# A change to a kernel

A Trainium2 kernel in raw Bass. Each change is traced through the code before it is run; then its result is given, and at the end why.

## The inputs

From the reference program:

~~~python
D_MODEL = 1024
BATCH = 1
SEQ = 1024
DEPTH = 1
DEC_BATCH = 8
DEC_SEQ = 8
PAST_LEN = 2048
PAGE_SIZE = 128
HEAD_DIM = 64
N_ATT_HEADS = 12
ATT_WIDTH = N_ATT_HEADS * HEAD_DIM
CONV_WIDTH = D_MODEL - ATT_WIDTH
MIX_WIDTH = ATT_WIDTH + CONV_WIDTH
CONV_K = 31
DILATED_BRANCHES = ((128, 1), (512, 4), (2048, 16))
MAX_WINDOW = 2048
N_BUCKETS = 32
MAX_EXACT = N_BUCKETS // 2
MAX_DISTANCE = 2048
N_MEM = 256
X_HEADS = 4
X_HEAD_DIM = D_MODEL // X_HEADS
D_FF = -(-(8 * D_MODEL) // (3 * 256)) * 256
EPS = 1e-6
ATT_SCALE = HEAD_DIM ** -0.5
X_SCALE = X_HEAD_DIM ** -0.5
kernel_name = 'hybrid_dilated_conformer_decoder_step'
_drawn_inputs = setup_inputs
def setup_inputs(seed: int = 0) -> dict:
    key = jax.random.key(seed)
    ks = jax.random.split(key, 32)
    f32 = jnp.float32
    buf_len = min(MAX_WINDOW, PAST_LEN)
    def nrm(k, shape, scale=1.0):
        return jax.random.normal(k, shape, f32) * scale
    def gain(k, shape):
        return 1.0 + 0.05 * jax.random.normal(k, shape, f32)
    return {
        'x_prompt': nrm(ks[0], (BATCH, SEQ, D_MODEL)),
        'x_sample': nrm(ks[1], (DEC_BATCH, DEC_SEQ, D_MODEL)),
        'mem_prompt': nrm(ks[2], (BATCH, N_MEM, D_MODEL)),
        'cache_win_k': nrm(ks[3], (DEPTH, DEC_BATCH, buf_len, N_ATT_HEADS, HEAD_DIM)),
        'cache_win_v': nrm(ks[4], (DEPTH, DEC_BATCH, buf_len, N_ATT_HEADS, HEAD_DIM)),
        'cache_conv': nrm(ks[5], (DEPTH, DEC_BATCH, CONV_K - 1, CONV_WIDTH), 0.5),
        'cache_mem_k': nrm(ks[6], (DEPTH, DEC_BATCH, N_MEM, X_HEADS, X_HEAD_DIM)),
        'cache_mem_v': nrm(ks[7], (DEPTH, DEC_BATCH, N_MEM, X_HEADS, X_HEAD_DIM)),
        'rpb_table': nrm(ks[8], (N_BUCKETS, N_ATT_HEADS), 0.5),
        'norm_mix_g': gain(ks[9], (DEPTH, D_MODEL)),
        'w_in': nrm(ks[10], (DEPTH, D_MODEL, 3 * ATT_WIDTH + 2 * CONV_WIDTH), D_MODEL ** -0.5),
        'conv_w': nrm(ks[11], (DEPTH, CONV_K, CONV_WIDTH), CONV_K ** -0.5),
        'conv_b': nrm(ks[12], (DEPTH, CONV_WIDTH), 0.02),
        'conv_ln_g': gain(ks[13], (DEPTH, CONV_WIDTH)),
        'conv_ln_b': nrm(ks[14], (DEPTH, CONV_WIDTH), 0.02),
        'w_out': nrm(ks[15], (DEPTH, MIX_WIDTH, D_MODEL), MIX_WIDTH ** -0.5),
        'norm_x_g': gain(ks[16], (DEPTH, D_MODEL)),
        'norm_mem_g': gain(ks[17], (DEPTH, D_MODEL)),
        'w_xq': nrm(ks[18], (DEPTH, D_MODEL, X_HEADS * X_HEAD_DIM), D_MODEL ** -0.5),
        'w_xk': nrm(ks[19], (DEPTH, D_MODEL, X_HEADS * X_HEAD_DIM), D_MODEL ** -0.5),
        'w_xv': nrm(ks[20], (DEPTH, D_MODEL, X_HEADS * X_HEAD_DIM), D_MODEL ** -0.5),
        'w_xo': nrm(ks[21], (DEPTH, X_HEADS * X_HEAD_DIM, D_MODEL), (X_HEADS * X_HEAD_DIM) ** -0.5),
        'norm_ffn_g': gain(ks[22], (DEPTH, D_MODEL)),
        'w_ffn_gate': nrm(ks[23], (DEPTH, D_MODEL, D_FF), D_MODEL ** -0.5),
        'w_ffn_up': nrm(ks[24], (DEPTH, D_MODEL, D_FF), D_MODEL ** -0.5),
        'w_ffn_down': nrm(ks[25], (DEPTH, D_FF, D_MODEL), D_FF ** -0.5),
        'norm_final_g': gain(ks[26], (D_MODEL,)),
    }
def setup_inputs(seed=0):
    import zlib
    import numpy as np
    out = dict(_drawn_inputs(seed))
    spreads = {}
    factors = {'conv_b': 4.631, 'conv_ln_g': 2.787, 'conv_ln_b': 8.0, 'norm_x_g': 8.0}
    for name, (base, spread) in spreads.items():
        noise = np.random.default_rng([zlib.crc32(name.encode()), seed]).standard_normal(out[name].shape)
        drawn = base * np.exp(spread * noise) if base else spread * noise
        out[name] = __import__('jax').numpy.asarray(drawn.astype(out[name].dtype))
    for name, factor in factors.items():
        out[name] = (out[name] * factor).astype(out[name].dtype)
    return out
~~~

## The kernel

This version passes the check below. Parts that the changes do not touch are left out, as marked.

~~~python
import math
from contextlib import ExitStack
import numpy as np
import concourse.bass as bass
from concourse import mybir
F32 = mybir.dt.float32
F32R = mybir.dt.float32r
ALU = mybir.AluOpType
ACT = mybir.ActivationFunctionType
AX = mybir.AxisListType
P = 128
D = 1024
KC = D // P
TP = 1024
NB, NI = 8, 8
TS = NB * NI
# ... lines 17 to 21 left out
HD, NH = 64, 12
AW = HD * NH
CW = D - AW
PAIRS = NH // 2
TAPS, HIST = 31, 30
BUF = 2048
# ... lines 28 to 35 left out
GL = ZERO + BUF + 16
STRIP = TP + 8
FAR, NEAR = 6, 4
KT = FAR + NEAR
NEAR0 = BUF - NEAR * P
FFT = FC // 2
def bucket_starts():
    def bucket(n):
        return n if n < 16 else min(31, 16 + int(math.log(n / 16) / math.log(128) * 16))
    return [next(n for n in range(BUF + 1) if bucket(n) >= b) for b in range(32)] + [BUF + 8]
# ... lines 46 to 50 left out
def layer_step(nc, A):
    ctx = ExitStack()
    with ctx:
        def sem(name):
            return ctx.enter_context(nc.semaphore(name))
# ... lines 56 to 68 left out
        q_blk = sb("q_blk", [P, PAIRS, NB, 32])
        ks_nat = sb("ks_nat", [TS, AW])
        vs_nat = sb("vs_nat", [P, AW])
        q_T = [xT[:, c, 0:TP] for c in range(PAIRS)]
        y_conv = xT[:, PAIRS:KC, :]
# ... lines 74 to 89 left out
        f_tab = sb("f_tab", [NH, BUF + 8], where=s0)
# ... lines 91 to 96 left out
        k_T = [sb(f"k_T{c}", [P, T], where=s_kv) for c in range(PAIRS)]
        v_nat = [sb(f"v_nat{c}", [P, QT, P], where=s_kv) for c in range(PAIRS)]
# ... lines 99 to 102 left out
        u_s = sb("u_s", [P, 2, NB, HIST + NI + 1], where=s1)
# ... lines 104 to 114 left out
        vn = sb("vn", [P, 4, KT, P], where=s2)
        srow = sb("srow", [P, KT * P + TS], where=s2)
        d_row = sb("d_row", [P, KT * P], where=s2)
        d_new = sb("d_new", [P, 2, TS], where=s2)
        pT_s = sb("pT_s", [P, KT + 1, P], where=s2)
# ... lines 120 to 130 left out
        d_strip = sb("d_strip", [P, BUF + NI], where=s2)
# ... lines 132 to 182 left out
        tools_f = norm_tools(s4, "f")
        act_hi = sb("act_hi", [P, 2, T], F32R, s4)
        act_lo = sb("act_lo", [P, 2, T], F32R, s4)
        gated = sb("gated", [P, 2, T], where=s4)
        f_th = sb("f_th", [P, T], where=s4)
        f_in = sb("f_in", [P, T], where=s4)
        factor = tools_f["tmp"][0]
        s4.close()
        s3.close()
        s5 = ExitStack()
        y_nat = [sb(f"y_nat{i}", [P, D], where=s5) for i in range(QT + 1)]
        s5.close()
        N_OUT = FIRST_QKV + 3 * PAIRS
        N_MEM = N_OUT + KC
        N_XQ = N_MEM + 2 * KC
        N_XO = N_XQ + KC
        N_FFN = N_XO + KC
        N_SLICES = N_FFN + 6 * FFT
        w_loaded = [sem(f"w_loaded{i}") for i in range(2)]
        w_ready = [sem(f"w_ready{i}") for i in range(2)]
        w_hi_done = sem("w_hi_done")
        w_used = [sem(f"w_used{i}") for i in range(2)]
        vec_loaded = sem("vec_loaded")
        vec_turned = sem("vec_turned")
        tab_loaded = sem("tab_loaded")
        tab_step = sem("tab_step")
        tab_stored = sem("tab_stored")
        gmix_loaded = sem("gmix_loaded")
        x_in = [sem(f"x_in{t}") for t in range(QT + 1)]
        x_loaded = [sem(f"x_loaded{i}") for i in range(3)]
        x_scaled = sem("x_scaled")
        x_rms = sem("x_rms")
        x_turned = sem("x_turned")
        hi_done = sem("hi_done")
        lo_done = sem("lo_done")
        tick = sem("tick")
        pool_step = sem("pool_step")
        s1a_over = sem("s1a_over")
        glu_ready = sem("glu_ready")
        a_done = sem("a_done")
        t_done = sem("t_done")
        dve_step = sem("dve_step")
        u_done = sem("u_done")
        cc_loaded = sem("cc_loaded")
        un_done = sem("un_done")
        qkv_ready = sem("qkv_ready")
        qkv_done = sem("qkv_done")
        kv_turned = sem("kv_turned")
        kv_done = sem("kv_done")
        v_out = sem("v_out")
        k_out = sem("k_out")
        conv_done = sem("conv_done")
        stored = sem("stored")
        ln_sums = sem("ln_sums")
        ln_act = sem("ln_act")
        ln_step = sem("ln_step")
# ... lines 239 to 244 stand in the diff
        sc_free = sem("sc_free")
        nm_ready = sem("nm_ready")
        ex_done = sem("ex_done")
        rr_done = sem("rr_done")
        t_full = [sem(f"t_full{i}") for i in range(3)]
        t_free = [sem(f"t_free{i}") for i in range(3)]
        st_ready = sem("st_ready")
        sr_done = sem("sr_done")
        snm_done = sem("snm_done")
        sx_done = sem("sx_done")
        srr_done = sem("srr_done")
        xr_turned = sem("xr_turned")
        xr_done = [sem(f"xr_done{i}") for i in range(2)]
        r_ready = sem("r_ready")
        r_added = sem("r_added")
        r_squared = sem("r_squared")
        r_summed = sem("r_summed")
        n_sum = sem("n_sum")
        n_rms = sem("n_rms")
        n_rinv = sem("n_rinv")
        n_diag = sem("n_diag")
        n_bc = sem("n_bc")
        n_tmp = sem("n_tmp")
        n_hi = sem("n_hi")
        n_lo = sem("n_lo")
        m_in = sem("m_in")
        m_step = sem("m_step")
        m_turned = sem("m_turned")
        m_hi_done = sem("m_hi_done")
        m_lo_done = sem("m_lo_done")
        m_read = sem("m_read")
        mw_hi = sem("mw_hi")
        m_kv_turned = sem("m_kv_turned")
        m_kv_done = sem("m_kv_done")
        mk_out = sem("mk_out")
        xq_ready = sem("xq_ready")
        xq_done = sem("xq_done")
        xs_ready = sem("xs_ready")
        xmx_done = sem("xmx_done")
        xe_done = sem("xe_done")
        xn_done = sem("xn_done")
        xt_turned = sem("xt_turned")
        xt_done = sem("xt_done")
        xv_ready = sem("xv_ready")
        xv_hi = sem("xv_hi")
        xv_lo = sem("xv_lo")
        c_in = [sem(f"c_in{i}") for i in range(4)]
        cq_ready = sem("cq_ready")
        ct_turned = [sem(f"ct_turned{i}") for i in range(2)]
        ct_done = [sem(f"ct_done{i}") for i in range(2)]
        cs_ready = sem("cs_ready")
        c_act = sem("c_act")
        c_dve = sem("c_dve")
        c_turned = sem("c_turned")
        co_ready = sem("co_ready")
        co_done = [sem(f"co_done{i}") for i in range(2)]
# ... lines 301 to 303 left out
        def own_head(h):
            return bank[h // 2][:, 256 * (h % 2):256 * (h % 2) + 256]\
                .rearrange("p (c b r) -> p c b r", c=2, b=4)[:, :, :, NI * h:NI * h + NI]
# ... lines 307 to 320 left out
        def proj_products(slot, rhs_hi, rhs_lo, groups, banks, chunks=KC):
            out = []
            for g, (t0, n) in enumerate(groups):
# ... lines 324 to 337 left out
        QKV = range(FIRST_QKV, FIRST_QKV + 3 * PAIRS)
# ... lines 339 to 349 left out
        STEPS, UNITS = 4 * PAIRS, 2 * PAIRS
# ... lines 351 to 391 left out
        def _(sp_):
# ... lines 393 to 428 left out
            sp_.dma_start(A["out_conv_s"][:, 0:HIST - NI, :], A["cache_conv3"][:, NI:HIST, :])\
# ... lines 430 to 442 left out
            sp_.dma_start(A["out_conv_s"][:, HIST - NI:HIST, :], us_nat[:, :]).then_inc(stored, 16)
# ... lines 444 to 451 left out
            third = (BUF - NI) // 3
            def keep_rows(b, of_values, part):
                src, dst = kept[of_values]
                row0 = b * BUF + part * third
                sp_.dma_start(dst[bass.ds(row0, third), :], src[bass.ds(row0 + NI, third), :]).then_inc(stored, 16)
            def store_v(c):
                sp_.wait_ge(kv_done, 6 * c + 6)
                sp_.dma_start(A["out_pv"].rearrange("(t p) c -> p t c", p=P)[:, :, c * P:(c + 1) * P],
                              v_nat[c][:, :, :]).then_inc(v_out, 16)
            def store_k(c):
                sp_.wait_ge(kv_done, 6 * c + 3)
# ... lines 463 to 465 left out
            for n in range(FIRST_QKV + 3, FIRST_QKV + 3 * PAIRS):
# ... lines 467 to 479 left out
            def load_sample_strip(c):
                for b in range(4):
                    for hh in range(2):
                        row = 32 * b + NI * hh
                        sp_.dma_start(d_strip[row:row + NI, :],
                                      bass.AP(tensor=A["g_scratch"].tensor, offset=(2 * c + hh) * GL + ZERO - 7,
                                              ap=[[1, NI], [1, BUF + NI]])).then_inc(d_loaded, 16)
            def load_far(rows, into, u, f0, f1, arrived):
                c, e = divmod(u, 2)
                cols = slice(c * P, (c + 1) * P)
                for b in range(4):
                    row0 = (4 * e + b) * BUF
                    groups = rows[row0:row0 + NEAR0, cols].rearrange("(g r) c -> g r c", r=16)
                    sp_.dma_start(into[0:96, b, 0:f1 - f0, :], groups[:, f0:f1, :]).then_inc(arrived, 16)
                groups = rows[4 * e * BUF:(4 * e + 4) * BUF, cols].rearrange("(b g r) c -> g b r c", b=4, r=16)
                for f in range(f0, f1):
                    g0 = 32 * (f // 2)
                    sp_.dma_start(into[96:P, :, f - f0, :], groups[g0:g0 + 32, :, 6 + f % 2, :]).then_inc(arrived, 16)
            def near_tiles(src, row0, t0, t1, c):
                return src[row0 + NEAR0 + t0 * P:row0 + NEAR0 + t1 * P, c * P:(c + 1) * P]\
                    .rearrange("(t p) c -> p t c", p=P)
            def load_keys(u, j):
                c, e = divmod(u, 2)
                buf, arrived = kb[(3 * u + j) % 2], kn_in[(3 * u + j) % 2]
                if j < 2:
                    load_far(ck_rows, buf, u, 4 * j, 4 + 2 * j, arrived)
                if j:
                    for b in range(4):
                        at, t0 = (2, 0) if j == 1 else (0, 2)
                        sp_.dma_start(buf[:, b, at:at + 2, :], near_tiles(ck_rows, (4 * e + b) * BUF, t0, t0 + 2, c))\
                           .then_inc(arrived, 16)
            def load_values(u):
                c, e = divmod(u, 2)
                load_far(cv_rows, vn, u, 0, FAR, vn_in)
                for b in range(4):
                    row0 = (4 * e + b) * BUF
                    sp_.dma_start(vn[:, b, FAR:KT, :], near_tiles(cv_rows, row0, 0, NEAR, c)).then_inc(vn_in, 16)
            def keys_turned(u, j):
                f = FILL[f"K{j}", u, 1 if j == 2 else 3]
                sp_.wait_ge(t_full[f % 3], f // 3 + 1)
            store_v(4)
            sp_.wait_ge(ln_step, 22)
            load_strips(0)
            sp_.wait_ge(d_made, 1)
            load_sample_strip(0)
            store_k(5)
            sp_.wait_ge(k_out, 96)
            load_keys(0, 0)
            sp_.wait_ge(kv_turned, 36)
            load_keys(0, 1)
            slot, use = weight_turn(N_OUT - 1)
            sp_.wait_ge(w_used[slot], use)
            load_values(0)
            store_v(5)
            for b in range(NB):
                sp_.dma_start(A["out_sk"][b, BUF - NI:BUF, :], ks_nat[b * NI:(b + 1) * NI, :]).then_inc(stored, 16)
                sp_.dma_start(A["out_sv"][b, BUF - NI:BUF, :], vs_nat[b * NI:(b + 1) * NI, :]).then_inc(stored, 16)
            for u in range(UNITS):
                keys_turned(u, 0)
                load_keys(u, 2)
                if u < UNITS - 1:
                    keys_turned(u, 1)
# ... lines 542 to 547 stand in the diff
                    if u % 2:
                        sp_.wait_ge(sc_free, 12 * (u + 1))
                        load_strips(u // 2 + 1)
                if u:
                    f = FILL["OS", u - 1, 0]
                    sp_.wait_ge(t_full[f % 3], f // 3 + 1)
                    load_values(u)
            for b in range(3):
                sp_.wait_ge(t_free[b], FILLS[b])
            sp_.dma_start(tools_x["tmp"][1][:, 0:D], A["norm_mem_g"].partition_broadcast(P)).then_inc(m_in, 16)
            for t in range(QT + 1):
                if t >= 6:
                    sp_.wait_ge(xr_turned, 2 * (t - 5))
                rows, src = (P, x_p[t * P:(t + 1) * P, :]) if t < QT else (TS, x_s)
                sp_.dma_start(xr_slot[t % 6][0:rows, :], src).then_inc(x_loaded[t // 3], 16)
            for t in range(2):
                sp_.wait_ge(xr_turned, 2 * (t + 7))
                sp_.dma_start(mn[:, t, :], A["mem_prompt"][t * P:(t + 1) * P, :]).then_inc(m_in, 16)
            def load_w_at(n, i, per, src):
                slot, use = weight_turn(n, i, per)
                hold(w_ready[slot], use - 1)
                sp_.dma_start(w_raw[slot][:, :].rearrange("p (k c) -> p k c", c=P), src)\
                   .then_inc(w_loaded[slot], 16)
            with sp_.Fori(1, KC // 2) as i:
                for c in range(2):
                    load_w_at(N_OUT + c, i, 2, A["w_out"][:, bass.ds((2 * i + c) * P, P)]
                              .rearrange("(k p) c -> p k c", p=P))
            def load_mem_w(i):
                for c, name in enumerate(("w_xk", "w_xv")):
                    load_w_at(N_MEM + c, i, 2, A[name][:, bass.ts(i, P)].rearrange("(k p) c -> p k c", p=P))
            for c, name in enumerate(("w_xk", "w_xv")):
                load_w(N_MEM + c, w_cols(A[name], 0))
            with sp_.Fori(1, KC) as i:
                load_mem_w(i)
            with sp_.Fori(0, KC // 2) as i:
                for c in range(2):
                    load_w_at(N_XQ + c, i, 2, A["w_xq"][:, bass.ds((2 * i + c) * P, P)]
                              .rearrange("(k p) c -> p k c", p=P))
            sp_.wait_ge(m_kv_done, 2 * KC + 2)
            sp_.dma_start(A["out_mv"].rearrange("(t p) c -> p t c", p=P), mv_nat[:, :, :]).then_inc(stored, 16)
            for c in range(2):
                load_w(N_XO + c, w_cols(A["w_xo"], c * P))
            for n in range(2 * NB):
                name, b = (("cache_mem_k", n) if n < NB else ("cache_mem_v", n - NB))
                if n < 4:
                    sp_.wait_ge(xs_ready, QT * (n + 1))
                elif n < NB + 4:
                    sp_.wait_ge(ct_turned[1], 2 * (n - 3))
                else:
                    sp_.wait_ge(co_ready, 2 * (n - NB - 3))
                sp_.dma_start(c_kv[n % 4][:, :, :], A[name][b, :, :].rearrange("(t p) c -> p t c", p=P))\
                   .then_inc(c_in[n % 4], 16)
            with sp_.Fori(1, KC // 2) as i:
                for c in range(2):
                    load_w_at(N_XO + c, i, 2, A["w_xo"][:, bass.ds((2 * i + c) * P, P)]
                              .rearrange("(k p) c -> p k c", p=P))
# ... lines 604 to 609 left out
                                  .rearrange("(k p) c -> p k c", p=P))
                        if batch is not None and k < 3:
                            keep_rows(batch, of_values, k)
            def load_down(n, i):
                for k in range(2):
                    if i is None:
                        src = A["w_ffn_down"][(FC - 2) * P:FC * P, k * 512:(k + 1) * 512]
                        slot, use = weight_turn(n + k)
                        sp_.wait_ge(w_ready[slot], use - 1)
                    else:
                        src = A["w_ffn_down"][bass.ds(i * (2 * P), 2 * P), k * 512:(k + 1) * 512]
                        slot, use = weight_turn(n + k, i, 6)
                        hold(w_ready[slot], use - 1)
                    sp_.dma_start(w_raw[slot][:, :].rearrange("p (k c) -> p k c", c=512),
                                  src.rearrange("(k p) c -> p k c", p=P)).then_inc(w_loaded[slot], 16)
            load_gate_up(N_FFN, None)
            with sp_.Fori(0, NB // 2) as i:
                for e in range(2):
                    load_gate_up(N_FFN + 4, 2 * i + e, i + NB // 2, e)
                    load_down(N_FFN + 8, 2 * i + e)
            with sp_.Fori(NB, FFT - 1) as i:
                load_gate_up(N_FFN + 4, i)
                load_down(N_FFN + 8, i)
            load_down(N_FFN + 6 * FFT - 2, None)
            for t in range(QT + 1):
                sp_.wait_ge(y_done[0], t + 1)
                sp_.wait_ge(y_done[1], t + 1)
                rows, dst = (P, A["out_yp"][t * P:(t + 1) * P, :]) if t < QT else (TS, A["out_ys"])
                sp_.dma_start(dst, y_nat[t][0:rows, :]).then_inc(stored, 16)
            sp_.wait_ge(mk_out, 16 * KC)
            sp_.wait_ge(v_out, 96)
            sp_.wait_ge(k_out, 96)
            sp_.wait_ge(stored, 16 * (3 + 2 * NB + 1 + 6 * NB + QT + 1))
        @block.gpsimd
        def _(pool):
            pool.memset(ident[:, :], 0.0).then_inc(pool_step, 1)
            pool.memset(ones[:, :], 1.0).then_inc(pool_step, 1)
            pool.memset(eps[:, :], EPS).then_inc(pool_step, 1)
            pool.memset(vec_nat[:, :], 0.0).then_inc(pool_step, 1)
            pool.wait_ge(pool_step, 1)
            pool.affine_select(out=ident[:, :], in_=ident[:, :], compare_op=ALU.not_equal, fill=1.0, base=0,
                               pattern=[[-1, P]], channel_multiplier=1).then_inc(pool_step, 1)
            pool.memset(q_blk[:, :, :, :], 0.0).then_inc(pool_step, 1)
            def split(slot, use, first=False, behind=0):
                pool.wait_ge(w_loaded[slot], 16 * use)
                if not first:
                    pool.wait_ge(w_used[slot], use - 1)
                    pool.sem_inc(tick, 1)
                pool.tensor_copy(w_hi[slot][:, :], w_raw[slot][:, :]).then_inc(w_hi_done, 1)
                pool.wait_ge(w_hi_done, 2 * use + (slot - 1 - behind))
                pool.tensor_tensor(w_lo[slot][:, :], w_raw[slot][:, :], w_hi[slot][:, :].bitcast(F32),
                                   ALU.subtract).then_inc(w_ready[slot], 1)
            for slot in range(2):
                split(slot, 1, True)
            with pool.Fori(2, N_OUT // 2 + 1) as use:
                for slot in range(2):
# ... lines 666 to 671 stand in the diff
            with pool.Fori(N_MEM // 2 + 1, N_XQ // 2 + 1) as use:
                for slot in range(2):
                    pool.wait_ge(mw_hi, 2 * use + (slot - 1 - N_MEM))
                    pool.tensor_tensor(w_lo[slot][:, :], w_raw[slot][:, :], w_hi[slot][:, :].bitcast(F32),
                                       ALU.subtract).then_inc(w_ready[slot], 1)
            with pool.Fori(N_XQ // 2 + 1, N_SLICES // 2 + 1) as use:
                for slot in range(2):
                    split(slot, use, behind=2 * KC)
        @block.tensor
        def _(pe):
            pe.wait_ge(pool_step, 5)
            def turn_x(t):
                rows = P if t < QT else TS
                pe.wait_ge(x_scaled, 2 * t + 2)
                for j in range(2):
                    if t >= 2:
                        pe.wait_ge(lo_done, 2 * (t - 2) + j + 1)
                    for i in range(4):
                        k = 4 * j + i
                        last = pe.transpose(bank[4 + 2 * (t % 2) + j][:, i * P:i * P + rows],
                                            x_nat[t][0:rows, k * P:(k + 1) * P], ident[0:rows, 0:rows])
                    last.then_inc(x_turned, 1)
            for t in range(3):
                turn_x(t)
            for e, (n, g) in enumerate(GLU):
                slot, use = weight_turn(n)
                pe.wait_ge(w_ready[slot], use)
                if n < 2:
                    t0, w = GROUPS[g]
                    pe.wait_ge(lo_done, 2 * ((t0 + w - 1) // P + 1))
                if e >= 4:
                    pe.wait_ge(*glu_out(e - 4))
                products = proj_products(slot, h_hi, h_lo, GROUPS[g:g + 1], bank[e % 4:e % 4 + 1])
                for third in range(3):
                    for _, out, w, r, start, stop in products[8 * third:8 * third + 8]:
                        last = pe.matmul(out, w, r, start=start, stop=stop)
                    if third == 2:
                        last.then_inc(*((glu_ready, 1) if g < 2 else (w_used[slot], 1)))
                    if (e, third) in TURN_AFTER:
                        turn_x(TURN_AFTER[e, third])
                if e == 3:
                    pe.wait_ge(vec_loaded, 16 * 7)
                    pe.wait_ge(lo_done, 2 * QT)
                    for c in range(2):
                        pe.transpose(bank[7][:, 64 * c:64 * c + 35], vec_nat[:, c * P:(c + 1) * P], ident[0:35, 0:35])
                    pe.transpose(bank[7][:, 128:152], gain_nat[:, :], ident[0:24, 0:24]).then_inc(vec_turned, 1)
                    pe.wait_ge(cc_loaded, 32)
                    for k in range(2):
                        for c in range(2):
                            last = pe.transpose(bank[6][:, 120 * (2 * k + c):120 * (2 * k + c) + 120],
                                                cc_nat[:, k, c * P:(c + 1) * P], ident[0:120, 0:120])
                    last.then_inc(vec_turned, 1)
            def turn_kv(c, which, j):
                r = 6 * c + 3 * which + j
                src, (t0, t1) = (v_T if which else k_T[c]), TURNS[j]
                out = bank[6 + r % 2]
# ... lines 728 to 730 left out
                else:
                    pe.wait_ge(kv_done, r - 1)
# ... lines 733 to 745 left out
            for n in QKV:
# ... lines 747 to 749 left out
                for g, out, w, r, start, stop in proj_products(slot, h_hi, h_lo, GROUPS, banks):
# ... lines 751 to 771 left out
                    if n == SUM_TILE and g < 2:
                        if g == 0:
                            pe.wait_ge(kv_done, 2 * (n - FIRST_QKV))
# ... lines 775 to 780 left out
                    if n == SQ_TILE and g < 2:
                        if g == 0:
                            pe.wait_ge(kv_done, 2 * (n - FIRST_QKV))
# ... lines 784 to 808 left out
            def sample_scores(u, j):
                c, e = divmod(u, 2)
                emptied(f"K{j}", u, 2 if j == 2 else 4)
                if 3 * u + j:
                    pe.wait_ge(sr_done, 3 * u + j)
                else:
                    pe.wait_ge(kv_done, 36)
# ... lines 816 to 859 left out
            def turn_sample_p(u):
                pe.wait_ge(sx_done, u + 1)
                for i, (t0, t1) in enumerate(NEW_TILES):
                    out, full = fill("PS", u, i)
                    for t in range(t0, t1):
                        n = P if t < KT else TS
                        last = pe.transpose(out[0:n, (t - t0) * P:(t - t0 + 1) * P], srow[:, t * P:t * P + n], ident[:, :])
                    last.then_inc(full, 1)
            def sample_values(u):
# ... lines 869 to 872 left out
                for t in range(KT + 1):
                    for b in range(4):
                        keys = vn[:, b, t, :] if t < KT else vs_nat[:, c * P:(c + 1) * P]
                        last = pe.matmul(out[32 * b:32 * b + 32, 0:P], pT_s[:, t, 32 * b:32 * b + 32], keys,
                                         start=t == 0, stop=t == KT)
# ... lines 878 to 882 left out
            pe.wait_ge(qkv_done, 9 * PAIRS)
            pe.wait_ge(kv_done, 6 * PAIRS)
# ... lines 885 to 923 left out
            def project_stream(n0, turns, step, rhs, banks, groups, free, ready, free_per, base=0):
                prods = [proj_products(s, *rhs, groups, banks[s]) for s in range(2)]
                ng = len(groups)
# ... lines 927 to 1148 left out
        def _(act):
# ... lines 1150 to 1182 left out
            def read_kv(c, which, j):
# ... lines 1184 to 1196 left out
                last.then_inc(kv_done, 1)
# ... lines 1198 to 1240 left out
            def turned_sample_p(u):
                for i, (t0, t1) in enumerate(NEW_TILES):
                    src, free = filled("PS", u, i)
                    full = min(t1, KT)
                    last = act.activation(pT_s[:, t0:full, :], src[:, 0:(full - t0) * P]
                                          .rearrange("p (t n) -> p t n", n=P), ACT.Copy)
                    if t1 > KT:
                        last = act.activation(pT_s[0:TS, KT, :], src[0:TS, (KT - t0) * P:(KT - t0 + 1) * P], ACT.Copy)
# ... lines 1249 to 1431 left out
        def _(dve):
# ... lines 1433 to 1437 left out
            dve.memset(u_p[:, :, :], 0.0).then_inc(dve_step, 1)
            dve.memset(u_s[:, :, :, :], 0.0).then_inc(dve_step, 1)
# ... lines 1440 to 1460 left out
            dve.tensor_copy(conv_vec[:, :, :], bank[7][:, 0:128].rearrange("p (c j) -> p c j", c=2)[:, :, 0:35])\
               .then_inc(dve_step, 1)
            dve.tensor_copy(gains[:, :], bank[7][:, 128:152]).then_inc(dve_step, 1)
            dve.wait_ge(dve_step, 4)
            dve.wait_ge(vec_turned, 2)
            dve.wait_ge(dve_step, 2)
# ... lines 1467 to 1471 left out
            last.then_inc(dve_step, 1)
# ... lines 1473 to 1500 left out
            for c in range(2):
                dve.tensor_copy(u_s[:, c, :, HIST:HIST + NI], u_new[:, c, :].rearrange("p (b i) -> p b i", b=NB))\
                   .then_inc(dve_step, 1)
            dve.wait_ge(dve_step, 7)
# ... lines 1505 to 1507 left out
            def read_qkv(n, g):
# ... lines 1509 to 1526 left out
                else:
                    dve.tensor_scalar(q_T[c][:, t0:TP], src[:, 0:LAST_P], HD ** -0.5, None, ALU.mult)
                    for hh in range(2):
                        half = slice(HD * hh, HD * hh + HD)
                        last = dve.tensor_scalar(q_blk[half, c, :, NI * hh:NI * hh + NI],
# ... lines 1532 to 1534 left out
            def conv_tap(unit):
                tap, c = CONV_UNITS[unit]
                w = conv_vec[:, c, tap:tap + 1]
                for part in range(2):
# ... lines 1539 to 1542 left out
                    else:
                        y = y_conv[:, c, TP:T].rearrange("p (b i) -> p b i", b=NB)
                        u = u_s[:, c, :, tap:tap + NI]
                    dve.scalar_tensor_tensor(out=y, in0=u, scalar=w, in1=y, op0=ALU.mult, op1=ALU.add)\
                       .then_inc(conv_done, 1)
            def centre(g):
                t0, n = GROUPS[g]
                dve.wait_ge(ln_sums, g + 1)
                for c in range(2):
                    dve.scalar_tensor_tensor(out=y_conv[:, c, t0:t0 + n], in0=bank[6 + g % 2][:, 0:n], scalar=-1.0 / CW,
                                             in1=y_conv[:, c, t0:t0 + n], op0=ALU.mult, op1=ALU.add)\
                       .then_inc(ln_step, 1)
            def spread(g):
                t0, n = GROUPS[g]
                dve.wait_ge(ln_act, 2 + g + 1)
                dve.reciprocal(ln_sd[:, t0:t0 + n], ln_sd[:, t0:t0 + n]).then_inc(ln_step, 1)
            def scale_rows():
                dve.wait_ge(ln_step, 10)
                for c in range(2):
                    for t0, n in GROUPS:
                        dve.tensor_tensor(y_conv[:, c, t0:t0 + n], y_conv[:, c, t0:t0 + n], ln_sd[:, t0:t0 + n],
                                          ALU.mult).then_inc(ln_step, 1)
            def swish(c):
                for g, (t0, n) in enumerate(GROUPS):
                    dve.wait_ge(ln_act, 5 + 2 * (3 * c + g) + 2)
                    dve.scalar_tensor_tensor(out=y_conv[:, c, t0:t0 + n], in0=ln_th[c][:, t0:t0 + n], scalar=1.0,
                                             in1=ln_sq[:, c, t0:t0 + n], op0=ALU.add, op1=ALU.mult)\
                       .then_inc(ln_step, 1)
            dve.wait_ge(pool_step, 6)
            dve.memset(vs_nat[:, :], 0.0).then_inc(dve_step, 1)
            for n in QKV:
                for g in range(3):
                    read_qkv(n, g)
                    for unit in conv_units(n, g):
                        conv_tap(unit)
                    if n == SUM_TILE - 1 and g == 2:
                        for c in range(2):
                            last = dve.tensor_scalar(half_vec[:, c, :], conv_vec[:, c, 33:35], 0.5, None, ALU.mult)
                        dve.wait_ge(conv_done, 2 + 2 * len(CONV_UNITS))
                        last.then_inc(ln_step, 1)
                    if n == SUM_TILE:
                        if g == 0:
                            centre(0)
                            centre(1)
                        elif g == 1:
                            centre(2)
                    if n == SQ_TILE:
                        if g == 1:
                            spread(0)
                            spread(1)
                        elif g == 2:
                            spread(2)
                            scale_rows()
                    if n == SQ_TILE + 1 and g < 2:
                        swish(g)
                    elif n == SQ_TILE + 1:
                        dve.wait_ge(ln_step, 22)
                        dve.memset(d_strip[:, :], 0.0).then_inc(d_made, 1)
            dve.memset(d_new[:, :, :], MASKED)
            dve.memset(pT_s[TS:P, KT, :], 0.0).then_inc(dve_step, 1)
            def filled(kind, at, i=0):
# ... lines 1604 to 1628 stand in the diff
                    dst = kt2[:, 2 * i:2 * i + 2, :].rearrange("p b n -> p (b n)") if j == 2 else kt01[:, i, :]
                    dve.tensor_copy(dst, src[:, :]).then_inc(free, 1)
            def bias_scores(d):
                if d % 4 == 0:
                    dve.wait_ge(strip_loaded, 32 * (d // 4 + 1))
                for m, (h, s, at, n, key0, qb, of) in enumerate(chunks(d)):
                    dve.wait_ge(sc_ready, 6 * d + m + 1)
                    first = P * (qb + 1) - key0
                    dve.tensor_tensor_reduce(out=sp[:, h, at:at + n], in0=bank[of][:, 0:n],
                                             in1=strip[h][:, first:first - n:-1], scale=1.0, scalar=LOWEST,
                                             op0=ALU.add, op1=ALU.max, accum_out=smax[:, h, s:s + 1]).then_inc(sc_free, 1)
                    if m < 2:
                        dve.wait_ge(sc_free, 6 * d + m + 1)
                        dve.tensor_scalar(nmax[:, h, 0:1], smax[:, h, 0:1], -1.0, None, ALU.mult).then_inc(nm_ready, 1)
                    elif m >= 4:
                        dve.wait_ge(sc_free, 6 * d + m + 1)
                        dve.tensor_scalar(nmax[:, h, 1:2], smax[:, h, 1:2], smax[:, h, 2:3], -1.0, ALU.max, ALU.mult)\
                           .then_inc(nm_ready, 1)
            def inverse_sums(d, s):
                if d:
                    f = FILL["P", d - 1, 4]
                    dve.wait_ge(t_full[f % 3], f // 3 + 1)
                for h in range(2):
                    dve.wait_ge(ex_done, 4 * d + 2 * s + h + 1)
                    dve.reciprocal(rrec[:, s, HD * h:HD * h + HD], rsum[:, h, s:s + 1].to_broadcast([P, HD]))\
                       .then_inc(rr_done, 1)
            def bias_sample(u, j):
# ... lines 1656 to 1661 stand in the diff
                if j == 2:
                    last = dve.tensor_tensor_reduce(out=srow[:, KT * P:], in0=bank[7][:, 256:256 + TS],
                                                    in1=d_new[:, e, :], scale=1.0, scalar=LOWEST,
                                                    op0=ALU.add, op1=ALU.max, accum_out=smx[:, 3:4])
                last.then_inc(sr_done, 1)
                if j == 2:
                    dve.wait_ge(sr_done, 3 * u + 3)
                    dve.tensor_reduce(smx[:, 4:5], smx[:, 0:4], AX.X, ALU.max).then_inc(snm_done, 1)
                    dve.wait_ge(snm_done, 2 * u + 1)
                    dve.tensor_scalar(snm[:, :], smx[:, 4:5], -1.0, None, ALU.mult).then_inc(snm_done, 1)
            def inverse_sample_sum(u):
                dve.wait_ge(sx_done, u + 1)
                dve.reciprocal(srr[:, :], srs[:, :]).then_inc(srr_done, 1)
            def read_values(d):
                c, a = divmod(d, 4)
                src, free = filled("O", d)
                for s, qb in enumerate((a, 7 - a)):
                    last = dve.tensor_tensor(xT[:, c, qb * P:(qb + 1) * P], src[:, s * P:(s + 1) * P],
                                             p_T[:, (18 + s) * P:(19 + s) * P], ALU.mult)
                last.then_inc(free, 1)
            def scale_sample(u):
                src, free = filled("OS", u)
                dve.wait_ge(srr_done, u + 1)
                dve.tensor_scalar(o_sb[:, :], src[:, 0:P], srr[:, 0:1], None, ALU.mult).then_inc(free, 1)
            def read_sample(u):
                c, e = divmod(u, 2)
                src, free = filled("OT", u)
                for hh in range(2):
                    half = slice(HD * hh, HD * hh + HD)
                    last = dve.tensor_copy(xT[half, c, TP + 32 * e:TP + 32 * e + 32].rearrange("p (b i) -> p b i", b=4),
                                           src[half, 0:P].rearrange("p (b r) -> p b r", b=4)
                                           [:, :, NI * hh:NI * hh + NI])
                last.then_inc(free, 1)
# ... lines 1695 to 1714 stand in the diff
                    read_sample(u - 1)
            inverse_sample_sum(UNITS - 1)
            read_values(STEPS - 1)
            scale_sample(UNITS - 1)
            read_sample(UNITS - 1)
            for b in range(3):
                dve.wait_ge(t_free[b], FILLS[b])
            dve.wait_ge(ln_step, 22)
            for k in range(KC):
                dve.wait_ge(n_hi, k + 1)
                dve.tensor_tensor(g_lo[:, k, :], xT[:, k, :], g_hi[:, k, :].bitcast(F32), ALU.subtract)\
                   .then_inc(n_lo, 1)
            dve.wait_ge(n_lo, KC)
            for t in range(QT + 1):
                n = P if t < QT else TS
                dve.wait_ge(xr_turned, 2 * t + 2)
                dve.tensor_copy(xT[:, 4:8, t * P:t * P + n],
                                bank[4 + 2 * (t % 2)][:, :].rearrange("p (k n) -> p k n", k=4)[:, :, 0:n])\
                   .then_inc(xr_done[1], 1)
            def add_residual(n0, tools, turn):
                dve.memset(tools["acc"][:, :], 0.0).then_inc(r_summed, 1)
                dve.sem_inc(r_added, 6)
                with dve.Fori(0, KC // 2) as i:
                    for s in range(2):
                        slot, use = weight_turn(n0 + s, i, 2)
                        for g, (t0, n) in enumerate(GROUPS):
                            if g < 2:
                                dve.wait_ge(r_ready, 4 * i + (16 * turn + 2 * s + g + 1))
                            else:
                                dve.wait_ge(w_used[slot], use)
                            place = xT[:, 2 * i + s, t0:t0 + n]
                            dve.tensor_tensor(place, bank[3 * s + g][:, 0:n], place, ALU.add)\
                               .then_inc(r_added, 1)
                        dve.wait_ge(r_squared, 2 * i + (KC * turn + s + 1))
                        dve.wait_ge(r_summed, 2 * i + ((KC + 1) * turn + s + 1))
                        dve.tensor_tensor(tools["acc"][:, :], tools["acc"][:, :], tools["sq"][s][:, :], ALU.add)\
                           .then_inc(r_summed, 1)
            def inverse_roots(tools, turn):
                dve.wait_ge(n_rms, 2 * turn + 2)
                for a, z, n in ((0, QT, P), (QT, QT + 1, TS)):
                    dve.reciprocal(tools["rinv"][0:n, a:z], tools["rms"][0:n, a:z]).then_inc(n_rinv, 1)
                dve.wait_ge(n_rinv, 2 * turn + 2)
            def diagonals(tools, turn):
                for t in range(QT + 1):
                    n = P if t < QT else TS
                    dve.tensor_scalar(tools["diag"][0:n, t, 0:n], ident[0:n, 0:n], tools["rinv"][0:n, t:t + 1], None,
                                      ALU.mult).then_inc(n_diag, 1)
            def norm_chunk(tools, turn, k):
                if k == 0:
                    dve.wait_ge(n_bc, 3 * turn + 3)
                if k >= 2 and turn < 2:
                    dve.wait_ge(n_lo, KC * (turn + 1) + k - 1)
                for g, (t0, n) in enumerate(TOKEN_BANKS):
                    x = xT[:, k, t0:t0 + n]
                    dve.scalar_tensor_tensor(out=x if turn == 2 else tools["tmp"][k % 2][:, t0:t0 + n], in0=x,
                                             scalar=gains[:, KC * turn + k:KC * turn + k + 1],
# ... lines 1771 to 1849 left out
            def pad_queries(b):
                if b >= 2:
                    dve.wait_ge(cs_ready, b - 1)
                for c in range(2):
                    last = dve.tensor_copy(cq_pad[b % 2][:, 32 * c:32 * c + 288].rearrange("p (h r) -> p h r", h=XH)
                                           [:, :, 0:NI],
                                           qx_s[:, :, b * NI:(b + 1) * NI].rearrange("p (h c) i -> p h c i", c=2)
# ... lines 1857 to 1984 left out
_OUTS = [('out_yp', (1, TP, D)), ('out_ys', (NB, NI, D)), ('out_pk', (1, 1, TP, NH, HD)),
         ('out_pv', (1, 1, TP, NH, HD)), ('out_conv_p', (1, 1, HIST, CW)), ('out_mk', (1, 1, NM, XH, XD)),
         ('out_mv', (1, 1, NM, XH, XD)), ('out_sk', (1, NB, BUF, NH, HD)), ('out_sv', (1, NB, BUF, NH, HD)),
# ... lines 1988 to 2017 left out
        views[name] = nc.dram_tensor(f"{name}_dram", shape, _mybir.dt.from_np(_np.dtype('float32')),
                                     kind="ExternalOutput").ap()
# ... lines 2020 to 2026 left out
~~~

## The check

Each version is built for the chip and then run in the instruction-level simulator with its race detector on. The run must end, and the outputs must be finite and agree with the reference within bounds. A version can fail by a data race, a semaphore race, a deadlock, NaN or inf, wrong values, a read of memory that it has not written, or a refusal by the build. The simulator fills memory that was never written with NaN and refuses most reads of bytes that still belong to an earlier tile. The race detector takes semaphore waits and drains, with what follows from them, as order. Queue order serves between TensorE's matmuls and transposes, except in the row-tile case below; on another engine it does not order a compute instruction's write after an earlier compute instruction's read, whatever the distance. It also counts as data races, when nothing orders them, two engines on one PSUM bank and 32-partition quadrant, reads included; two matmuls from different row tiles of one tiling mode into one bank and quadrant; and two Pool instructions in which different Q7 cores both read or both write the same 16 partitions, the cores being counted from each operand's start partition. A wait on an engine's compute instruction covers its earlier compute instructions. Most reads of SBUF or PSUM bytes last written under another tensor's name are refused, padding included.

## Change 1, to the kernel above

~~~diff
--- before.py
+++ after.py
@@ -239,6 +239,7 @@
         strip_loaded = sem("strip_loaded")
         d_loaded = sem("d_loaded")
         d_made = sem("d_made")
+        dn_made = sem("dn_made")
         kn_in = [sem(f"kn_in{i}") for i in range(2)]
         vn_in = sem("vn_in")
         sc_ready = sem("sc_ready")
@@ -542,6 +543,7 @@
                     load_keys(u + 1, 0)
                     if u % 2:
                         sp_.wait_ge(d_made, u // 2 + 2)
+                        sp_.wait_ge(dn_made, u // 2 + 1)
                         load_sample_strip(u // 2 + 1)
                     keys_turned(u, 2)
                     load_keys(u + 1, 1)
@@ -666,6 +668,19 @@
                     split(slot, use)
             for slot in range(2):
                 split(slot, N_OUT // 2 + 1)
+            def bias_rows(c):
+                pool.wait_ge(d_loaded, 128 * (c + 1))
+                if c:
+                    pool.wait_ge(sr_done, 6 * c)
+                far = d_row[:, 0:FAR * P].rearrange("p (f n) -> p f n", n=P)
+                groups = d_strip[:, BUF + NI - 1:BUF + NI - 1 - NEAR0:-1].rearrange("p (g r) -> p r g", r=16)
+                pool.tensor_copy(far[:, :, 0:96], groups[:, 0:FAR, :])
+                for q in range(3):
+                    pool.tensor_copy(far[:, 2 * q:2 * q + 2, 96:P], groups[:, 6:8, 32 * q:32 * q + 32])
+                pool.tensor_copy(d_row[:, FAR * P:KT * P], d_strip[:, 7 + NEAR * P:7:-1]).then_inc(d_made, 1)
+            pool.wait_ge(kv_done, 6 * PAIRS)
+            for c in range(PAIRS):
+                bias_rows(c)
             with pool.Fori(N_OUT // 2 + 2, N_MEM // 2 + 1) as use:
                 for slot in range(2):
                     split(slot, use)
@@ -1604,25 +1619,18 @@
                 f = FILL[kind, at, i]
                 dve.wait_ge(t_full[f % 3], f // 3 + 1)
                 return bank[4 + f % 3], t_free[f % 3]
-            def bias_rows(c):
+            def new_rows(c):
                 dve.wait_ge(d_loaded, 128 * (c + 1))
                 if c:
                     dve.wait_ge(sr_done, 6 * c)
                 else:
                     dve.wait_ge(dve_step, 9)
-                far = d_row[:, 0:FAR * P].rearrange("p (f n) -> p f n", n=P)
-                groups = d_strip[:, BUF + NI - 1:BUF + NI - 1 - NEAR0:-1].rearrange("p (g r) -> p r g", r=16)
-                dve.tensor_copy(far[:, :, 0:96], groups[:, 0:FAR, :])
-                for q in range(3):
-                    dve.tensor_copy(far[:, 2 * q:2 * q + 2, 96:P], groups[:, 6:8, 32 * q:32 * q + 32])
-                dve.tensor_copy(d_row[:, FAR * P:KT * P], d_strip[:, 7 + NEAR * P:7:-1])
                 for e in range(2):
                     for b in range(4):
                         rows = slice(32 * b, 32 * b + 32)
                         at = NI * (4 * e + b)
                         last = dve.tensor_copy(d_new[rows, e, at:at + NI], d_strip[rows, 7::-1])
-                last.then_inc(d_made, 1)
-                dve.wait_ge(d_made, c + 2)
+                last.then_inc(dn_made, 1)
             def turned_keys(u, j):
                 for i in range(2 if j == 2 else 4):
                     src, free = filled(f"K{j}", u, i)
@@ -1656,6 +1664,10 @@
                 e = u % 2
                 n = 256 if j == 2 else 512
                 dve.wait_ge(st_ready, 3 * u + j + 1)
+                if u % 2 == 0 and j == 0:
+                    dve.wait_ge(d_made, u // 2 + 2)
+                if u % 2 == 0 and j == 2:
+                    dve.wait_ge(dn_made, u // 2 + 1)
                 last = dve.tensor_tensor_reduce(out=srow[:, 512 * j:512 * j + n], in0=bank[7][:, 0:n],
                                                 in1=d_row[:, 512 * j:512 * j + n], scale=1.0, scalar=LOWEST,
                                                 op0=ALU.add, op1=ALU.max, accum_out=smx[:, j:j + 1])
@@ -1695,20 +1707,20 @@
             for d in range(STEPS):
                 u, second = divmod(d, 2)
                 if d % 4 == 0:
-                    bias_rows(d // 4)
+                    new_rows(d // 4)
                 turned_keys(u, 2 if second else 0)
                 if u and not second:
                     inverse_sample_sum(u - 1)
                 bias_scores(d)
-                inverse_sums(d, 0)
                 bias_sample(u, 1 if second else 0)
-                inverse_sums(d, 1)
                 if second:
                     if u:
                         scale_sample(u - 1)
                     bias_sample(u, 2)
                 else:
                     turned_keys(u, 1)
+                inverse_sums(d, 0)
+                inverse_sums(d, 1)
                 if d:
                     read_values(d - 1)
                 if second and u:
~~~

### Trace

1. Hunks in order.
   - Semaphores: `dn_made` is added.
   - SP: before `load_sample_strip(u // 2 + 1)` one more wait, on `dn_made`, follows the one on `d_made`.
   - Pool: a new `bias_rows(c)` reads `d_strip`, writes all parts of `d_row` and increments `d_made`. It runs for c = 0..5 between `split(slot, N_OUT // 2 + 1)` and the next `Fori`, behind `kv_done` 36.
   - DVE: `bias_rows` becomes `new_rows`, which writes only `d_new` and increments `dn_made`. The trailing `dve.wait_ge(d_made, c + 2)` goes.
   - DVE `bias_sample`: waits on `d_made` and `dn_made` at even u.
   - DVE main loop: both `inverse_sums` calls move behind `bias_sample`, `scale_sample` and `turned_keys(u, 1)`.

2. `dn_made` counts. `last.then_inc(dn_made, 1)` fires once per c, so it reaches c + 1. SP at u = 1 waits for 1 before loading strip 1; at u = 9 it waits for 5 before strip 5. u = 11 is excluded by `u < UNITS - 1`. `last` is the eighth copy, and a wait on it covers the seven before it. Is `d_strip` overwritten under a reader? SP waits for Pool's read (`d_made` u//2 + 2: u = 1 gives 2, u = 9 gives 6) and for DVE's read. Those two waits hold both readers.

3. `d_made` now has two incrementing engines. DVE's memset of `d_strip` gives 1, and Pool gives c + 2. Can Pool's increment meet SP's `sp_.wait_ge(d_made, 1)`? Pool first waits for `d_loaded` 128, which the DMAs of `load_sample_strip(0)` supply, and SP issues those only after its wait. Can Pool's c = 1 increment meet a wait for 2? It needs `d_loaded` 256, issued behind SP's wait for 2, and `sr_done` 6, behind DVE's wait for 2 at u = 0. Each increment is ordered after the wait below it, so there is no semaphore race here.

4. `d_loaded` counts. Four b times two hh gives eight DMAs of 16, or 128 per strip. Pool and DVE wait for 128(c + 1), a full total, so no partial count is trusted, which matters because the Trainium skill's DMA page says that an intermediate value does not say which bytes have landed. Strip c + 1 is issued only after both readers have passed strip c, so its early increments cannot fill the previous count.

5. Pool's operands. `far` is [128, 6, 128] over columns 0 to 767. `groups` runs from 2055 down through 1536 elements, split into g = 96 and r = 16. `groups[:, 0:FAR, :]` is [128, 6, 96], matching `far[:, :, 0:96]`. For q = 0, 1, 2, `groups[:, 6:8, 32q:32q+32]` is [128, 2, 32], matching two tiles of `far` columns 96 to 127. The last copy moves 512 elements, from 519 down to 8, into columns 768 to 1279. All 1280 columns of `d_row` are written. Everything is SBUF float32, with partitions in dim 0 starting at 0, so the GPSIMD bar on PSUM is not touched. Backward steps are only element steps; the Trainium skill states no bar on them for this engine, and the SBUF operand page describes later dims as plain element steps.

6. Do the Pool copies race one another? Each Q7 core handles the same 16 partitions in every copy, since all operands start at partition 0, and the five destinations are disjoint columns. For c = 1, the first copy overwrites c = 0's output; Pool waits for `sr_done` 6, whose increments follow DVE's wait for `d_made` 2, which follows c = 0's last copy. That write after write is ordered by semaphores.

7. Are `d_strip`'s bytes written before Pool reads all 128 rows? The DMAs fill rows 32b to 32b + 15 and DVE's memset fills the rest. The memset increments `d_made`, SP waits for it, and the DMAs complete `d_loaded`, on which Pool waits. Both writers are behind that chain.

8. `d_row` sits in the reused `s2` space, and its writer changes engine. Who used those bytes before?
   - PE: `split(slot, N_OUT // 2 + 1)` carries `pool.wait_ge(w_used[slot], use - 1)` for both slots, i.e. the two last QKV slices.
   - ACT, and what it turned from K and V: `pool.wait_ge(kv_done, 6 * PAIRS)` is the final count, 36.
   - DVE: the `d_strip` memset stands behind `ln_step` 22, and the convolution and norm work is behind that. DVE's K and V reads feed the transposes covered by `kv_done`.
   
   The exact overlay and the end of `read_qkv` are left out; the printed waits cover each engine.

9. DVE's use of `d_row`. `bias_sample(0, 0)` waits for `d_made` 2, j = 1 and j = 2 follow it, and u = 1 reuses the same rows. At u = 10 the wait is for 7, Pool's c = 5. The reverse direction: Pool overwrites at c only after `sr_done` 6c, all three increments of every u below 2c. For `d_new`, `new_rows(c)` has the same `sr_done` wait, and at c = 0 `dve_step` 9 stands after the MASKED memset. Even u, j = 2, waits for `dn_made` u//2 + 1. Reads and writes are both closed.

10. Does Pool's new position block weights? Slices N_OUT and N_OUT + 1 are split before it. SP's printed loads from N_OUT + 2 (`Fori(1, KC // 2)`) come after the whole unit loop, so Pool has nothing to split meanwhile. Nor is there a cycle: SP at u = 1 needs Pool c = 0 and DVE d = 0; Pool c = 1 then needs strip 1 and `sr_done` 6, reached at d = 3; DVE at d = 4 needs strip 1.

11. The moved `inverse_sums`. At d = 0 the order is now scores, `bias_sample(0, 0)`, K1 turned, then both reciprocals. At d = 1 it is `bias_sample(1's j = 1)`, j = 2, then the reciprocals. Could PE require `rr_done` of step d before K1, OS or sample scores of the same step? PE's and ACT's step loops are left out. What is printed points the other way: `inverse_sums(d)` waits for `FILL["P", d - 1, 4]`, `read_values(d - 1)` falls in step d, and after the loop `read_values(STEPS - 1)` stands with no `inverse_sums`. Those fit the P turn of step d being issued during step d + 1. No printed line closes a cycle, and none wholly excludes it.

12. The moved reads themselves. `rrec` keeps its guard on `t_full` of P(d - 1, 4), and each reciprocal keeps `ex_done` 4d + 2s + h + 1. `rsum` of step d + 1 needs nmax of step d + 1, later on DVE. `scale_sample` uses `srr`, not `rrec`, so it loses nothing.

13. Later reuse of `s2`. Pool's last copies are behind DVE's wait for 7, and DVE's own reads precede the final `read_sample` increments of `t_free`. SP waits for `FILLS[b]` on all three banks before loading into the next space, so Pool's accesses are behind it too.

14. Weighing: no fault is found in the printed lines. The riskiest new access is Pool's write of `d_row` while DVE may still read it; `pool.wait_ge(sr_done, 6 * c)` closes it, and `dve.wait_ge(d_made, u // 2 + 2)` closes the read. The remaining doubt is a deadlock through the unseen PE order around `rr_done`. The forecast is a pass.

Verdict before the run: it passes the check (chance of passing: 77 in 100).

### Result

The version passed the check.

## Why change 1 passed

A near version failed with a data race:

~~~text
RaceCondition: Single-core race (core 0)
WRITE(d_new) without proper synchronization with prior op WRITE(d_new) which is DVE instruction #296, but this WRITE is only synchronized with DVE instructions through #290.
Prior Instruction I-11584 : DVE Memset out=[dt.float32@d_new_set:[[128, 128], [1, 128]]] mode=Const constant=4048155338 
Current Instruction I-11587 : DVE TensorCopy wait:S[d_loaded]>=128 out=[dt.float32@d_new_set:[[128, 32], [1, 8]]] in=[dt.float32@d_strip_set+7:[[2056, 32], [-1, 8]]] 
~~~

From that version to this one:

~~~diff
--- before.py
+++ after.py
@@ -1622,4 +1622,8 @@
             def new_rows(c):
                 dve.wait_ge(d_loaded, 128 * (c + 1))
+                if c:
+                    dve.wait_ge(sr_done, 6 * c)
+                else:
+                    dve.wait_ge(dve_step, 9)
                 for e in range(2):
                     for b in range(4):
~~~

The near version broke in `new_rows`, where DVE rewrites `d_new` that DVE itself wrote or read earlier. At c = 0 the earlier access is `dve.memset(d_new[:, :, :], MASKED)`, which has no increment of its own. The following `pT_s` memset raises `dve_step` to 9: two `u_p`/`u_s` memsets, two bank copies, one `last`, two `u_s` copies, the `vs_nat` memset, this one. A wait on an engine's compute instruction covers its earlier compute instructions, so `dve.wait_ge(dve_step, 9)` orders the copies after the memset.

The near version lacks that line. Its message pairs Memset I-11584 on `d_new` with TensorCopy I-11587, whose only wait is `d_loaded`>=128, synchronized through DVE #290 while the memset is #296. The message decides it: DVE queue order did not order this write after the earlier one.

The `sr_done` branch of the same hunk keeps a later rewrite behind the earlier reads of `d_new`; its loss alone was not run. In the kernel before the change, the same two waits stood in DVE's `bias_rows`. Pool's `d_row` writes are held separately by `pool.wait_ge(sr_done, 6 * c)` and DVE's reads by `dve.wait_ge(d_made, u // 2 + 2)`.

On a chip. No chip run of this version is shown, and a pass in the simulator leaves that open.

The trace in hindsight. The forecast was right. Step 9 decided it: it names both guards on `d_new`, and `dve_step` recounts to 9 after the MASKED memset. Step 14 ranked `d_row` as riskiest and did not single out `d_new`, whose guard the near run shows to be needed. Step 8 rested on the left-out `s2` overlay, and step 11 on PE's and ACT's left-out loops around `rr_done`. The pass settles step 11's deadlock doubt and the overlay doubt for the simulator only.

To carry over. When a DVE routine is split and part moves to another engine, check that the part left behind keeps its semaphore waits against DVE's own earlier memset and reads of the same buffer, since queue order did not serve here.
